# A change to a kernel

A Trainium2 kernel in raw Bass. Each change is traced through the code before it is run; then its result is given, and at the end why.

## The inputs

From the reference program:

~~~python
D_MODEL = 1024
BATCH = 1
SEQ = 2048
DEPTH = 2
DEC_BATCH = 1
DEC_SEQ = 64
PAST_LEN = 1024
CHUNK = 64
Q_BLOCK = 128
EPS = 1e-6
ROPE_BASE = 10000.0
MLA_HEADS = 8
QK_NOPE = 64
QK_ROPE = 32
V_HEAD = 64
Q_LORA = 384
KV_LORA = 256
M_HEADS = 4
M_DK = 64
M_DV = 128
G_HEADS = 8
G_DK = 128
G_DV = 128
CONV_W = 4
MIX_A = MLA_HEADS * V_HEAD + M_HEADS * M_DV
MIX_C = G_HEADS * G_DV
G_CONV_CH = 2 * G_HEADS * G_DK + G_HEADS * G_DV
IN_A_SIZES = (Q_LORA, KV_LORA, QK_ROPE, M_HEADS * M_DK, M_HEADS * M_DK, M_HEADS * M_DV,
              M_HEADS, M_HEADS, M_HEADS * M_DV, MIX_A)
IN_C_SIZES = (G_CONV_CH, G_HEADS, G_HEADS, MIX_C)
IN_A_DIM = sum(IN_A_SIZES)
IN_C_DIM = sum(IN_C_SIZES)
kernel_name = 'hybrid_mla_mlstm_gdn_stream_step'
~~~

The reference program's inputs, by name, type and shape:

~~~text
x_prompt: float32 [1, 2048, 1024]
x_sample: float32 [1, 64, 1024]
c_prompt: float32 [1, 1024]
c_sample: float32 [1, 1024]
cache_kv_latent: float32 [1, 1024, 256]
cache_k_rope: float32 [1, 1024, 32]
state_mlstm_C: float32 [1, 4, 64, 128]
state_mlstm_n: float32 [1, 4, 64]
state_mlstm_m: float32 [1, 4]
state_gdn_S: float32 [1, 8, 128, 128]
state_gdn_conv: float32 [1, 3, 3072]
a_w_ada: float32 [1024, 3072]
a_b_ada: float32 [3072]
a_g_norm: float32 [1024]
a_w_in: float32 [1024, 3240]
a_g_q_a: float32 [384]
a_w_q_b: float32 [384, 8, 96]
a_g_kv_a: float32 [256]
a_w_kv_b: float32 [256, 8, 128]
a_b_i: float32 [4]
a_b_f: float32 [4]
a_g_out: float32 [4, 128]
a_w_out: float32 [1024, 1024]
c_w_ada: float32 [1024, 3072]
c_b_ada: float32 [3072]
c_g_norm: float32 [1024]
c_w_in: float32 [1024, 4112]
c_w_conv: float32 [4, 3072]
c_a_log: float32 [8]
c_dt_bias: float32 [8]
c_g_out: float32 [128]
c_w_out: float32 [1024, 1024]
g_final: float32 [1024]
~~~

## The kernel

This version passes the check below. Parts that the changes do not touch are left out, as marked.

~~~python
from contextlib import ExitStack
import concourse.bass as bass
from concourse import mybir
F32 = mybir.dt.float32
ALU = mybir.AluOpType
ACT = mybir.ActivationFunctionType
AXX = mybir.AxisListType.X
P = 128
D = 1024
SEQ = 2048
DEC = 64
PAST = 1024
KD = D // P
NT = SEQ // P
NP = PAST // P
TS = NT
# ... lines 17 to 26 left out
PROMPT, SAMPLE = 0, 1
CONST_NAMES = ["ident", "upto", "after", "neg", "diag", "ones"]
BATCHES = [[4 * k + j for j in range(4)] for k in range(NT // 4)] + [[TS]]
# ... lines 30 to 44 left out
def tile_rounds(eng, body):
    for t in range(2):
        body(t, t, 0, t + 1)
    with eng.Fori(1, NT // 2 - 1) as i:
        for u in range(2):
            body(i * 2 + u, u, i, i * 2 + u + 1)
    for t in range(NT - 2, NT + 1):
# ... lines 52 to 270 left out
def project_a(nc, io, sc, K):
    with ExitStack() as ctx:
# ... lines 273 to 298 left out
        CA, CC = D // NT, 3 * D // NT
# ... lines 300 to 320 left out
        def slot(name, t):
            s = SLOTS.index(name)
# ... lines 323 to 326 left out
        def _(sp):
            names = list(PARTS)
            for name, (c0, c1) in PARTS.items():
                if name in names[2:]:
                    sp.wait_ge(part_in[names[names.index(name) - 2]], 16)
# ... lines 332 to 342 left out
            def store(t, u, i, nxt):
# ... lines 344 to 358 left out
                if n == P:
# ... lines 360 to 363 left out
                    if not isinstance(t, int) or t < NT - 2:
# ... lines 365 to 367 left out
            for s in (st_c, st_g, st_y, st_v, st_r, st_k, st_q):
                sp.wait_ge(s, 16 * (NT + 1))
            for s in st_ada:
                sp.wait_ge(s, 32 * (NT // 2))
        @block.gpsimd
        def _(pool):
# ... lines 374 to 379 left out
            def body(t, u, i, nxt):
# ... lines 381 to 385 left out
                if not isinstance(t, int) or t <= NT - 2:
                    pool.wait_ge(x_scaled, t + 1)
                if not isinstance(t, int) or t < NT - 2:
                    pool.dma_start(x[u][:, :], io["x_prompt"][bass.ds((t + 2) * P, P), :]).then_inc(x_in[u], 16)
                elif t == NT - 2:
# ... lines 391 to 643 left out
def attend(nc, io, sc, K):
    with ExitStack() as ctx:
# ... lines 646 to 651 left out
        v = sb("v", [P, NT + 1, H * DV])
        q = [sb(f"q{u}", [DQ, H, P]) for u in range(2)]
        prob = [sb(f"prob{u}", [P, SEQ]) for u in range(2)]
        probT = [sb(f"probT{u}", [P, NT, P]) for u in range(4)]
# ... lines 656 to 685 left out
        COLS = (NT + 1) * MH
        free_a, free_b = ps[:, 512:1024], ps[:, 1536:2048]
        upto, ones = (K["consts"][:, CONST_NAMES.index(n), :] for n in ("upto", "ones"))
        def flat(a):
            return a[:, :, :].rearrange("p t h -> p (t h)")
        order = [TS] + list(range(NT))
# ... lines 692 to 697 left out
        def at(t):
            return order.index(t)
# ... lines 700 to 764 left out
        def _(pool):
# ... lines 766 to 789 left out
            pool.wait_ge(o_out, NT + 1)
            pool.dma_start(sc["mix"][SEQ - P:SEQ, 0:512], o_sb[NT % 2][:, :]).then_inc(stored[NT % 2], 16)
            for u in range(2):
                pool.wait_ge(stored[u], 16 * ((NT + 2 - u) // 2))
            pool.wait_ge(m_init_in, 48)
        @block.tensor
        def _(pe):
# ... lines 797 to 877 left out
            for s in STEPS:
# ... lines 879 to 886 left out
                if 0 <= p < N // 2:
                    m = tiles[head(2 * p)[0]]
                    js = list(range(m))[(m + 1) // 2:] if half else list(range(m))[:(m + 1) // 2]
# ... lines 890 to 945 left out
        def _(dve):
            ch = Chain(dve, den_own)
            f, li = K["mif"][:, :, MH:], K["mif"][:, :, 0:MH]
            def gates(s):
# ... lines 950 to 969 left out
                if s == 26:
# ... lines 971 to 975 left out
                    for h in range(MH):
                        ch.link(nc.vector.tensor_tensor_scan(mend[:, 0:NT, h], tot[:, 0:NT, h], lt[:, 0:NT, h], zero[:, :],
                                                             ALU.add, ALU.max))
                    ch.link(nc.vector.tensor_copy(prev[:, 1:NT, :], mend[:, 0:NT - 1, :]))
# ... lines 980 to 1036 left out
def mlstm(nc, io, sc, K):
    with ExitStack() as ctx:
# ... lines 1039 to 1042 left out
        TILES = NT + 1
# ... lines 1044 to 1072 left out
        ident, negm = (K["consts"][:, CONST_NAMES.index(n), :] for n in ("ident", "neg"))
# ... lines 1074 to 1106 left out
        def _(sp):
# ... lines 1108 to 1117 left out
            def store_state(s):
                pre, last = "ps"[s], (NT - 1, TS)[s]
# ... lines 1120 to 1350 left out
                n, u = rows(t), t % RING
                dve.wait_ge(h_rstd, t + 1)
                ch.link(nc.vector.tensor_tensor(hm[:n, :, :], hm[:n, :, :],
                                                ms[:n, 8:12].unsqueeze(2).broadcast_to([n, MH, MV]), ALU.mult))
                dve.wait_ge(rest_in[u], 48 * (t // RING + 1))
                nc.vector.tensor_tensor(mix[u][:n, 512:], hm[:n, :, :].rearrange("p h v -> p (h v)"), g2[u][:n, :],
                                        ALU.mult).then_inc(h_ready, 1)
            def state(t):
                s = which(t)
                done(dve, "CB", t)
                ch.link(nc.vector.tensor_tensor(C[s][:, :, :], C[s][:, :, :],
                                                ex[0:MK, t, 8:12].unsqueeze(2).broadcast_to([MK, MH, MV + 1]), ALU.mult))
                for half, name in enumerate(("CA", "CB")):
                    o, free = take(dve, name, t)
                    nc.vector.tensor_tensor(C[s][:, 2 * half:2 * half + 2, :], C[s][:, 2 * half:2 * half + 2, :],
                                            o[0:MK, 0:2 * (MV + 1)].rearrange("p (h v) -> p h v", v=MV + 1), ALU.add).then_inc(free, 1)
                    used(dve, name, t)
            scaled(0)
            mask(0)
            weigh(0)
            for t in range(TILES):
                if t + 1 < TILES:
                    scaled(t + 1)
                heads(t)
                if t + 1 < TILES:
                    mask(t + 1)
                gated(t)
                state(t)
                if t + 1 < TILES:
                    weigh(t + 1)
                if t == 1:
                    dve.wait_ge(w_in, 48)
                if t >= 1:
                    residual(t - 1, 0)
                    residual(t - 1, 1)
            residual(TS, 0)
            residual(TS, 1)
def project_c(nc, io, sc, K):
    with ExitStack() as ctx:
        def sb(name, shape):
            return ctx.enter_context(nc.sbuf_tensor("d_" + name, shape, F32))
        def sem(name):
            return nc.alloc_semaphore("d_" + name)
        NB = GC // P
        W = 4 * P
        w_in = sb("w_in", [P, KD, W_C])
        AHEAD, FEW = 3, 5
        x = [sb(f"x{u}", [P, D]) for u in range(AHEAD)]
        xn = [sb(f"xn{u}", [P, D]) for u in range(2)]
        xs = sb("xs", [P, 3])
        hT = [sb(f"hT{u}", [P, KD, W]) for u in range(2)]
        past = [sb(f"past{s}", [P, 3, NB]) for s in range(2)]
        prow = sb("prow", [3 * NB, P])
        mrow = sb("mrow", [32, P])
        xb = [sb(f"xb{u}", [P, 3 + W]) for u in range(2)]
        cv = sb("cv", [P, W])
        sl = [sb(f"sl{u}", [P, W]) for u in range(2)]
        junk = sb("junk", [P, P])
        ts = [sb(f"ts{u}", [P, 4, P]) for u in range(2)]
        tz = sb("tz", [P, 512])
        zo = sb("zo", [P, 512])
        pst = [ctx.enter_context(nc.psum_tensor(f"d_pst{i}", [P, 4, P], F32)) for i in range(2)]
        bank = [ctx.enter_context(nc.psum_tensor(f"d_bank{i}", [P, 512], F32)) for i in range(3)]
        tok = [ctx.enter_context(nc.psum_tensor(f"d_tok{i}", [P, 4, P], F32)) for i in range(2)]
        psc = ctx.enter_context(nc.psum_tensor("d_psc", [P, 512], F32))
        filled = [sem(f"filled{b}") for b in range(3)]
        freed = [sem(f"freed{b}") for b in range(3)]
        turned = [sem(f"turned{b}") for b in range(2)]
        turned_out = [sem(f"turned_out{b}") for b in range(2)]
        (past_in, pastT, past_set, past_zero, wconv_half, x_squared, x_mean, x_rstd, x_scaled, xT_done, hT_done) = (
            sem(n) for n in ("past_in", "pastT", "past_set", "past_zero", "wconv_half", "x_squared", "x_mean", "x_rstd",
                             "x_scaled", "xT_done", "hT_done"))
        act_own, mod_set = sem("act_own"), sem("mod_set")
        (headed, tailed, convolved, tanhed, silu_done, z_tanh, own) = (
            sem(n) for n in ("headed", "tailed", "convolved", "tanhed", "silu_done", "z_tanh", "own"))
        tailT, tail_out, tail_stored = sem("tailT"), sem("tail_out"), sem("tail_stored")
        x_in, x_late = ([sem(f"{n}{u}") for u in range(AHEAD)] for n in ("x_in", "x_late"))
        st_t = [sem(f"st_t{u}") for u in range(2)]
        st_s = [sem(f"st_s{u}") for u in range(2)]
        st_z = sem("st_z")
# ... lines 1431 to 1437 stand in the diff
                self.kind, self.r, self.a, self.b = kind, r, a, b
                self.n = DEC if r == 0 else P
                self.tiles = len(ROUNDS[r]) if r is not None else 0
                self.w = self.n * self.tiles
        work, late = [Item("norm", 0), Item("norm", 1, 0), Item("x", 0)], []
        def put_block(r, b):
            turn = Item("turn", r, b)
            turn.block = Item("block", r, b)
            work.append(turn.block)
            late.append(turn)
# ... lines 1448 to 1457 stand in the diff
                rest += [Item("z", q, j, half) for j in range(len(ROUNDS[q])) for half in range(2)] + \
                        [Item("ab", q, j) for j in range(len(ROUNDS[q]))]
            for b in range(NB):
                put_block(r, b)
# ... lines 1462 to 1472 stand in the diff
            if r == 1 or r == len(ROUNDS) - 1:
                work += rest
                rest = []
        work += late + [Item("tails", len(ROUNDS) - 1)]
        blocks = [w for w in work if w.kind == "block"]
        turns = [w for w in work if w.kind == "turn"]
        xs_items = [w for w in work if w.kind == "x"]
        norms = [w for w in work if w.kind == "norm"]
        zs = [w for w in work if w.kind == "z"]
        banked = [w for w in work if w.kind in ("block", "z", "ab")]
        for group in (blocks, turns, xs_items, norms, zs):
            for k, w in enumerate(group):
                w.k = k
        for k, w in enumerate(banked):
            w.bank, w.held = k % 3, k // 3 + 1
        wide = [w for w in turns if w.a < 2 * GH]
        tokens = [w for w in turns if w.a >= GH]
        for k, w in enumerate(tokens):
            w.v = k
        for w in wide:
            w.stored = sum(1 for y in wide if y.k % 2 == w.k % 2 and y.k <= w.k)
        rounds_x = {r: sum(len(ROUNDS[y]) for y in range(r + 1)) for r in range(len(ROUNDS))}
        block = ctx.enter_context(nc.Block())
        def load_x(eng, k):
            t, u = xtiles[k], k % AHEAD
            eng.dma_start(x[u][:rows(t), :], sc["x1"][t * P:t * P + rows(t), :]).then_inc((x_in if k < FEW else x_late)[u], 16)
# ... lines 1499 to 1505 stand in the diff
        @block.sync
        def _(sp):
            sp.dma_start(prow[:, :], io["state_gdn_conv"].rearrange("j (b p) -> (j b) p", p=P)).then_inc(past_in, 16)
            for s in range(2):
                sp.dma_start(mrow[16 * s:16 * s + 16, :], sc["ada"][s, 0:2 * D].rearrange("(b p) -> b p", p=P)).then_inc(past_in, 16)
            for k in range(AHEAD):
                load_x(sp, k)
            load_w(sp, 0)
            for k in range(AHEAD, FEW):
                sp.wait_ge(x_scaled, k - AHEAD + 1)
                load_x(sp, k)
            for w in work:
                if w.kind == "z":
                    row = ROUNDS[w.r][w.a] * P
                    sp.wait_ge(freed[w.bank], w.held)
                    sp.dma_start(sc["z"][row:row + w.n, w.b * 512:(w.b + 1) * 512], zo[:w.n, :]).then_inc(st_z, 16)
                if w.kind != "turn":
                    continue
                t0 = ROUNDS[w.r][0]
                if w.a < 2 * GH:
                    u = w.k % 2
                    sp.wait_ge(silu_done, w.k + 1)
                    dst = sc["g_qT" if w.a < GH else "g_kT"][t0:t0 + w.tiles, :, w.a % GH, 0:w.n]
                    sp.dma_start(dst.rearrange("j c n -> c j n"),
                                 sl[u][:, 0:w.w].rearrange("c (j n) -> c j n", n=w.n)).then_inc(st_s[u], 16)
                if w.a >= GH:
                    u = w.v % 2
                    sp.wait_ge(turned_out[u], w.v // 2 + 1)
                    dst = sc["qkv"][t0 * P:t0 * P + w.w, w.a * P:(w.a + 1) * P]
                    sp.dma_start(dst.rearrange("(j p) c -> p j c", p=w.n), ts[u][:w.n, 0:w.tiles, :]).then_inc(st_t[u], 16)
            for u in range(2):
                sp.wait_ge(st_t[u], 16 * len(tokens[u::2]))
                sp.wait_ge(st_s[u], 16 * sum(1 for w in wide if w.k % 2 == u))
            sp.wait_ge(st_z, 16 * len(zs))
        @block.gpsimd
        def _(pool):
            nc.gpsimd.memset(past[PROMPT][:, :, :], 0.0).then_inc(past_zero, 1)
            pool.wait_ge(past_zero, 1)
            for w in work:
                if w.kind == "norm":
                    n = w.n
                    pool.wait_ge(x_mean, w.k + 1)
                    nc.gpsimd.tensor_tensor(xs[:n, 2:3], xs[:n, 1:2], K["expo"][:n, 0:1], ALU.pow).then_inc(x_rstd, 1)
                    if FEW <= w.k + AHEAD < len(xtiles):
                        pool.wait_ge(x_scaled, w.k + 1)
                        load_x(pool, w.k + AHEAD)
                elif w.kind == "block":
                    u = w.k % 2
                    if w.k >= 2:
                        pool.wait_ge(convolved, w.k - 1)
                    if w.a == 0 and w.r == 0:
                        pool.wait_ge(past_set, 1)
                    ends = past[SAMPLE if w.r == 0 else PROMPT][:, :, w.a]
                    nc.gpsimd.tensor_copy(xb[u][:, 0:3], ends).then_inc(headed, 1)
                    pool.wait_ge(freed[w.bank], w.held)
                    pool.wait_ge(headed, w.k + 1)
                    nc.gpsimd.tensor_copy(ends, xb[u][:, w.w:w.w + 3]).then_inc(tailed, 1)
                    pool.wait_ge(tailed, w.k + 1)
        @block.tensor
        def _(pe):
            pe.wait_ge(past_in, 48)
            nc.tensor.transpose(psc[:, 128:160], mrow[:, :], ident[0:32, 0:32])
            nc.tensor.transpose(psc[:, 0:3 * NB], prow[:, :], ident[0:3 * NB, 0:3 * NB]).then_inc(pastT, 1)
            for w in work:
                n = w.n
                if w.kind in ("block", "z", "ab"):
                    if w.r == 0:
                        pe.wait_ge(w_sem[w.a // 4 if w.kind == "block" else -1], 16)
                    if w.held > 1:
                        pe.wait_ge(freed[w.bank], w.held - 1)
                    o = bank[w.bank]
                if w.kind == "x":
                    pe.wait_ge(x_scaled, w.k + 1)
                    for k in range(KD):
                        if k % 4 == 0 and w.k > 0:
                            pe.wait_ge(hT_done, 2 * w.k - 1 + k // 4)
                        mm = nc.tensor.transpose(pst[k // 4][:, k % 4, :n], xn[w.k % 2][:n, k * P:(k + 1) * P], ident[:n, :n])
                        if k % 4 == 3:
                            mm.then_inc(xT_done, 1)
                elif w.kind == "block":
                    if w.a == 0:
                        pe.wait_ge(hT_done, 2 * rounds_x[w.r])
                    for k in range(KD):
                        mm = nc.tensor.matmul(o[:, 0:w.w], w_in[:, k, w.a * P:(w.a + 1) * P], hT[w.r % 2][:, k, 0:w.w],
                                              start=(k == 0), stop=(k == KD - 1))
                    mm.then_inc(filled[w.bank], 1)
                elif w.kind in ("z", "ab"):
                    c0, width = (GC + 16 + w.b * 512, 512) if w.kind == "z" else (GC, 16)
                    for k in range(KD):
                        mm = nc.tensor.matmul(o[:n, 0:width], hT[w.r % 2][:, k, w.a * P:w.a * P + n],
                                              w_in[:, k, c0:c0 + width], start=(k == 0), stop=(k == KD - 1))
                    mm.then_inc(filled[w.bank], 1)
                elif w.kind == "turn":
                    if w.a >= GH:
                        u = w.v % 2
                        pe.wait_ge(silu_done, w.k + 1)
                        if w.v >= 2:
                            pe.wait_ge(turned_out[u], w.v // 2)
                        for j in range(w.tiles):
                            mm = nc.tensor.transpose(tok[u][:n, j, :], sl[w.k % 2][:, j * n:(j + 1) * n], ident)
                        mm.then_inc(turned[u], 1)
                elif w.kind == "tails":
                    pe.wait_ge(past_set, 1)
                    pe.wait_ge(tailed, 1 + max(b.k for b in blocks if (b.r == 0) == (w.r == 0)))
                    if w.r > 0:
                        pe.wait_ge(tail_out, 1)
                    nc.tensor.transpose(psc[0:3 * NB, 0:P], past[SAMPLE if w.r == 0 else PROMPT][:, :, :].rearrange("p j b -> p (j b)"),
                                        ident).then_inc(tailT, 1)
        @block.scalar
        def _(act):
            ch = Chain(act, act_own)
            tails = 0
            for w in work:
                n = w.n
                if w.kind == "norm":
                    if w.k > 0:
                        act.wait_ge(x_mean, w.k)
# ... lines 1623 to 1630 stand in the diff
                elif w.kind == "x":
                    s = SAMPLE if w.r == 0 else PROMPT
                    if w.k == 0:
                        act.wait_ge(mod_set, 2)
                    for k in range(KD):
                        if k % 4 == 0:
                            act.wait_ge(xT_done, 2 * w.k + 1 + k // 4)
                        ins = nc.scalar.activation(hT[w.r % 2][:, k, w.a * P:w.a * P + n], pst[k // 4][:, k % 4, :n],
                                                   ACT.Identity, bias=K["shift"][:, 1, k, s:s + 1],
                                                   scale=K["scale"][:, 1, k, s:s + 1])
                        if k % 4 == 3:
                            ins.then_inc(hT_done, 1)
                elif w.kind == "block":
                    u = w.k % 2
                    if w.k in LOAD_AT:
                        load_w(act, LOAD_AT[w.k])
                    act.wait_ge(filled[w.bank], w.held)
                    if w.k >= 2:
                        act.wait_ge(silu_done, w.k - 1)
                        act.wait_ge(tailed, w.k - 1)
                    nc.scalar.activation(xb[u][:, 3:3 + w.w], bank[w.bank][:, 0:w.w], ACT.Copy).then_inc(freed[w.bank], 1)
                    act.wait_ge(convolved, w.k + 1)
                    act.wait_ge(tailed, w.k + 1)
                    nc.scalar.activation(xb[u][:, 3:3 + w.w], cv[:, 0:w.w], ACT.Tanh).then_inc(tanhed, 1)
                elif w.kind == "z":
                    act.wait_ge(filled[w.bank], w.held)
                    if w.k >= 1:
                        z = zs[w.k - 1]
                        act.wait_ge(freed[z.bank], z.held)
                    nc.scalar.activation(tz[:n, :], bank[w.bank][:n, :], ACT.Tanh, scale=0.5).then_inc(z_tanh, 1)
                elif w.kind == "turn" and w.a >= GH:
                    u = w.v % 2
                    act.wait_ge(turned[u], w.v // 2 + 1)
                    if w.a < 2 * GH:
                        for j in range(w.tiles):
                            t = ROUNDS[w.r][j]
                            ch.link(nc.scalar.activation(junk[:n, :], tok[u][:n, j, :], ACT.Square, accum_out=K["ss"][:n, t, w.a - GH:w.a - GH + 1]))
                    if w.v >= 2:
                        act.wait_ge(st_t[u], 16 * (w.v // 2))
                    nc.scalar.activation(ts[u][:n, 0:w.tiles, :], tok[u][:n, 0:w.tiles, :], ACT.Copy).then_inc(turned_out[u], 1)
                elif w.kind == "tails":
                    if tails:
                        act.wait_ge(tail_stored, 16)
                    tails += 1
                    act.wait_ge(tailT, tails)
                    nc.scalar.activation(prow[:, :], psc[0:3 * NB, 0:P], ACT.Copy).then_inc(tail_out, 1)
                    act.wait_ge(tail_out, tails)
                    out = io["s_conv" if w.r == 0 else "p_conv"]
                    act.dma_start(out.rearrange("j (b p) -> (j b) p", p=P), prow[:, :]).then_inc(tail_stored, 16)
            act.wait_ge(tail_stored, 32)
        @block.vector
        def _(dve):
            ch = Chain(dve, own)
            nc.vector.tensor_scalar(K["wconv"][:, :], K["wconv"][:, :], 0.5, None, ALU.mult).then_inc(wconv_half, 1)
            dve.wait_ge(pastT, 1)
            mt = psc[:, 128:160].rearrange("p (s b) -> p b s", s=2)
            nc.vector.tensor_copy(K["shift"][:, 1, :, :], mt[:, 0:8, :]).then_inc(mod_set, 1)
            nc.vector.scalar_tensor_tensor(K["scale"][:, 1, :, :], mt[:, 8:16, :], 1.0,
                                           K["cols"][:, 75:83].unsqueeze(2).broadcast_to([P, 8, 2]), ALU.add, ALU.mult).then_inc(mod_set, 1)
            nc.vector.tensor_copy(past[SAMPLE][:, :, :], psc[:, 0:3 * NB].rearrange("p (j b) -> p j b", b=NB)).then_inc(past_set, 1)
            dve.wait_ge(wconv_half, 1)
            for w in work:
                n = w.n
                if w.kind == "norm":
                    dve.wait_ge(x_squared, w.k + 1)
                    nc.vector.tensor_scalar(xs[:n, 1:2], xs[:n, 0:1], EPS, None, ALU.add).then_inc(x_mean, 1)
                    dve.wait_ge(x_rstd, w.k + 1)
                    nc.vector.tensor_scalar(xn[w.k % 2][:n, :], x[w.k % AHEAD][:n, :], xs[:n, 2:3], None, ALU.mult).then_inc(x_scaled, 1)
                elif w.kind == "block":
                    u = w.k % 2
                    if w.k >= 1:
                        dve.wait_ge(silu_done, w.k)
                    dve.wait_ge(headed, w.k + 1)
                    dve.wait_ge(freed[w.bank], w.held)
                    tap = [K["wconv"][:, j * NB + w.a:j * NB + w.a + 1] for j in range(CW)]
                    ch.link(nc.vector.tensor_scalar(cv[:, 0:w.w], xb[u][:, 0:w.w], tap[0], None, ALU.mult))
                    for j in range(1, CW):
                        ins = nc.vector.scalar_tensor_tensor(cv[:, 0:w.w], xb[u][:, j:j + w.w], tap[j],
                                                             cv[:, 0:w.w], ALU.mult, ALU.add)
                        if j < CW - 1:
# ... lines 1711 to 1727 left out
                elif w.kind == "ab":
                    dve.wait_ge(filled[w.bank], w.held)
                    t = ROUNDS[w.r][w.a]
# ... lines 1731 to 1831 left out
def local(nc, io, sc, K):
    with ExitStack() as ctx:
# ... lines 1834 to 1838 left out
        TILES = NT + 1
# ... lines 1840 to 1843 left out
        u16 = sb("u16", [P, NT + 1, 2 * GH])
        soft = sb("soft", [P, NT + 1, 2 * GH])
        lr = sb("lr", [P, NT + 1, GH])
        lb = sb("lb", [P, NT + 1, GH])
        Gc = sb("Gc", [P, NT + 1, GH])
# ... lines 1849 to 1861 left out
        order.append(("qq", TILES - 1))
# ... lines 1863 to 2030 left out
        def _(dve):
            ch = Chain(dve, own)
            NTH = [P, NT + 1, GH]
# ... lines 2034 to 2076 left out
def recur(nc, io, sc, K):
    with ExitStack() as ctx:
# ... lines 2079 to 2083 left out
        TILES = NT + 1
# ... lines 2085 to 2161 left out
        def _(sp):
# ... lines 2163 to 2201 left out
            for t in range(TILES):
                if t - 4 in FIRST:
                    k = FIRST.index(t - 4)
# ... lines 2205 to 2221 left out
            store_state(PROMPT, NT - 1)
# ... lines 2223 to 2343 left out
        def _(act):
# ... lines 2345 to 2376 left out
            for t in range(TILES):
# ... lines 2378 to 2400 left out
                if t - 3 in FIRST:
                    solver.turn(act, FIRST.index(t - 3))
# ... lines 2403 to 2533 left out
def build(nc, io):
# ... lines 2535 to 2538 left out
    with ExitStack() as ctx:
# ... lines 2540 to 2542 left out
        sc = {"ym": scratch("ym", (T, S_W)), "v": scratch("v", (T, H * DV)), "kT": scratch("kT", (DQ, H, T)),
# ... lines 2544 to 2546 left out
              "g_T": scratch("g_T", ((NT + 1) * 32, 1024)), "g_TTd": scratch("g_TTd", ((NT + 1) * 32, 1024))}
        for name in ("g_kT", "g_qT", "g_aT", "g_nA"):
            sc[name] = scratch(name, (NT + 1, P, GH, P))
        sc["g_D"] = scratch("g_D", (NT + 1, 32, 1024))
        K = {}
        T1 = NT + 1
# ... lines 2553 to 2583 left out
def shape_tables():
# ... lines 2585 to 2597 left out
    return consts, np.ascontiguousarray(cs.reshape(NT + 1, P, DR).transpose(1, 0, 2).reshape(P, -1))
# ... lines 2599 to 2614 left out
~~~

## The check

Each version is built for the chip and then run in the instruction-level simulator with its race detector on. The run must end, and the outputs must be finite and agree with the reference within bounds. A version can fail by a data race, a semaphore race, a deadlock, NaN or inf, wrong values, a read of memory that it has not written, or a refusal by the build. The simulator fills memory that was never written with NaN and refuses most reads of bytes that still belong to an earlier tile.

## Change 1, to the kernel above

~~~diff
--- before.py
+++ after.py
@@ -1431,7 +1431,7 @@
         ident = K["consts"][:, 0, :]
         parts = [(c, c + 4 * P) for c in range(0, GC, 4 * P)] + [(GC, W_C)]
         w_sem = [sem(f"w_in{j}") for j in range(len(parts))]
-        ROUNDS = [[TS]] + [list(range(r, r + 4)) for r in range(0, NT, 4)]
+        ROUNDS = [[TS], [0, 1]] + [list(range(r, r + 4)) for r in range(2, NT - 2, 4)] + [[NT - 2, NT - 1]]
         xtiles = [t for r in ROUNDS for t in r]
         class Item:
             def __init__(self, kind, r, a=0, b=0):
@@ -1448,10 +1448,11 @@
             while len(late) > (2 if r <= 1 else 1):
                 work.append(late.pop(0))
         for j in range(4):
-            if j < 3:
+            if j + 1 < len(ROUNDS[1]):
                 work.append(Item("norm", 1, j + 1))
             put_block(0, j)
-            work.append(Item("x", 1, j))
+            if j < len(ROUNDS[1]):
+                work.append(Item("x", 1, j))
         rest = []
         for r in range(1, len(ROUNDS)):
             for q in (0, 1) if r == 1 else (r,):
@@ -1462,11 +1463,12 @@
                 if r == 1 and b + 4 < NB:
                     put_block(0, b + 4)
                 starts, ends = (range(19, 23), range(20, 24)) if r == 1 else (range(3, 19, 5), range(5, 21, 5))
-                if r + 1 < len(ROUNDS) and b in ends:
+                following = len(ROUNDS[r + 1]) if r + 1 < len(ROUNDS) else 0
+                if b in ends and ends.index(b) < following:
                     work.append(Item("x", r + 1, ends.index(b)))
-                if r + 1 < len(ROUNDS) and b in starts:
+                if b in starts and starts.index(b) < following:
                     work.append(Item("norm", r + 1, starts.index(b)))
-                if b % 2 == 1 and (r > 1 or b > 8):
+                if rest and b % 2 == 1 and (r > 1 or b > 8):
                     work.append(rest.pop(0))
                 if r == 1 and b == 22:
                     work.append(Item("tails", 0))
@@ -1499,7 +1501,7 @@
         def x_loaded(eng, k):
             same = [j for j in range(len(xtiles)) if j % AHEAD == k % AHEAD and j <= k and (j < FEW) == (k < FEW)]
             eng.wait_ge((x_in if k < FEW else x_late)[k % AHEAD], 16 * len(same))
-        LOAD_AT = {4: 2, 8: 3, 11: len(parts) - 1, 17: 4, 24: 5}
+        LOAD_AT = {1: 1, 4: 2, 8: 3, 11: len(parts) - 1, 17: 4, 24: 5}
         def load_w(eng, j):
             c0, c1 = parts[j]
             eng.dma_start(w_in[:, :, c0:c1], io["c_w_in"][:, c0:c1].rearrange("(k p) n -> p k n", p=P)).then_inc(w_sem[j], 16)
@@ -1623,8 +1625,6 @@
                     if w.k > 1:
                         act.wait_ge(xT_done, 2 * (w.k - 1))
                     x_loaded(act, w.k)
-                    if w.k == FEW - 1:
-                        load_w(act, 1)
                     nc.scalar.activation(xn[w.k % 2][:n, :], x[w.k % AHEAD][:n, :], ACT.Square, scale=float(D) ** -0.5,
                                          accum_out=xs[:n, 0:1]).then_inc(x_squared, 1)
                     act.wait_ge(x_squared, w.k + 1)
~~~

### Trace

1. The hunks in order.
   - `ROUNDS` becomes `[[16],[0,1],[2..5],[6..9],[10..13],[14,15]]`: six rounds and still 17 tiles. It alters widths `w.w`, `hT[r % 2]`, and every count taken from `work`.
   - The prologue makes norms and x items only for the tiles of round 1.
   - The later rounds make norm and x items by `following`, and `rest.pop(0)` is guarded.
   - `LOAD_AT` gains `1: 1`, on `w_in` part 1 and `w_sem[1]`.
   - The `load_w(act, 1)` at norm `FEW - 1` goes; no wait goes with it.

2. The head of `work` by hand: norm0, norm1, x0, norm2, block(0,0), x1, block(0,1), x2, block(0,2), turn(0,0), block(0,3), turn(0,1). Round 1 then interleaves block(1,b) with block(0,b+4) for b = 0..19. At b=19 norm3 comes; at 20, x3 then norm4; at 21, x4, norm5; at 22, x5, norm6, tails 0; at 23, x6. In rounds 2 and 3, norms stand at b = 3, 8, 13, 18 and x at 5, 10, 15, 20. In round 4 `following` is 2, so norm15 is at 3, x15 at 5, norm16 at 8, x16 at 10. In round 5 `following` is 0. All 17 tiles get one norm and one x, in matching order.

3. Can the `xn` pair be overwritten early or lock up? Norm k waits `xT_done >= 2*(k-1)`, so x0..x(k-2) must stand earlier. Norm2 needs x0, norm3 needs x1, norm4 needs x2, norm16 needs x14 (round 3, b=20); all do. Each x k waits `x_scaled >= k+1` and its norm is earlier. No cycle here.

4. Are the `x` loads still in step? SP loads k = 0, 1, 2, then k = 3 after `x_scaled >= 1` and k = 4 after 2, before its store loop. Norm0 and norm1 need nothing from SP's later work. Pool at norm2 waits `x_scaled >= 3` and loads 5 into `x[2]`; at norm13 it loads 16. Norm4 waits `x_in[1] >= 32` (k = 1 and 4), norm5 `x_late[2] >= 16`. Load 3 is issued only after norm0 finished, hence after ACT passed its 16, so two DMAs in flight never share a semaphore. The late use of norm3 and norm4 only leaves data waiting.

5. Is weight part 1 there before the first reader? Block indices: (0,0..3) are 0..3, (1,0) is 4, (0,4) is 5. ACT issues `load_w(act, 1)` at block 1; PE waits `w_sem[1] >= 16` at block 5. At the old place, norm4, it would now come after b=20, so the move is what avoids the cycle. Round 1 has no wait of its own: (1,4) is block 12, after (0,4) waited. Part 2 is issued at block 4 and first read by (0,8), block 13; part 3 at 8 for (0,12), block 21; part 4 at 17 for block 29; part 5 at 24 for block 37. Part 6 is issued at 11 and first used by z(0,0,0), after block 23 at b=9. Each part is issued once into its own columns.

6. Do z and ab items run out or survive too long? Round 1: `rest` is 2+1 for round 0 and 4+2 for round 1, 9 in all. Pops at b = 9, 11, ..., 23 take 8, and the last, ab(1,1), is added after b=23. Rounds 2, 3, 4 each have 12 entries and 12 odd b. Round 5 has 6, popped by b=11, where the guard stops an empty pop.

7. Does an x item overwrite `hT` still needed? x3 (round 2) writes `hT[0]` at b=20. Round 0's readers are block(0,23) at b=19 and z/ab at b = 9, 11, 13. PE transposes for x3 follow them on its queue, and ACT writes after `xT_done`. The Trainium skill's TensorE page states that matmuls start and complete in program order, so that increment covers the earlier reads. x7 (round 3) writes `hT[1]` at round 2, b=5, after ab(1,1). x15 (round 5) writes `hT[1]` in round 4, after round 3's twelve pops. No early overwrite.

8. Does PE see complete `hT`? `rounds_x` is 1, 3, 7, 11, 15, 17. Block(1,0) waits 6, after x2; block(2,0) waits 14, after x6; block(5,0) waits 34, after x16. Round 1 reads columns 0:256, exactly those x1 and x2 wrote; the unwritten 256:512 are first read in round 3, when x7..x10 have filled them.

9. Do 256-wide blocks carry the convolution history rightly? Pool copies `xb[u][:, w.w:w.w+3]`, i.e. 256:259, the last three values of a buffer starting at offset 3. Round 2 takes them from `past[PROMPT]`, after `tailed` was waited. The ACT copy covers 3:259 and taps read at most 3:259. Buffer reuse is by block index (`silu_done >= k-1`, `convolved >= k-1`), not by width. No unwritten columns are read.

10. Do stores and transposes fit two tiles? Round 1 token rows are 0:256, with `ts[:, 0:2, :]`; round 5 rows 1792:2048. `g_qT[t0:t0+tiles]` takes 0:2 and 14:16. Totals use `len(tokens)`, `wide`, `zs`, so the final waits follow. Turns remain first in, first out, so turn k still matches block k's `sl[k % 2]`.

11. Do the rotated banks keep order? `w.bank = k % 3` is recomputed over the new list. PE waits `freed[bank] >= held-1` before filling, and ACT's block and z reads and DVE's ab read wait `filled >= held`. An ACT release (block) and a later release in the same bank are thus separated by PE's next fill, so each value has one increment behind it. Lines 1711 to 1727 hold the last silu steps and DVE's z part, with the `sl` and `zo` waits; they are left out, and nothing printed ties them to four tiles.

12. Tails 0 at b=22 follows block(0,23); the last tails waits on block index 143. Both precede in `work`. `act.wait_ge(tail_stored, 32)` still matches two stores.

13. Weighing: no fault was found. The riskiest access is the read of `w_in` part 1 at block 5, closed by `LOAD_AT` issuing it at block 1 against `w_sem[1]`; next is x3's overwrite of `hT[0]`, closed by `xT_done` behind PE's queue. Only the unseen DVE lines leave doubt. The forecast is a pass.

Verdict before the run: it passes the check (chance of passing: 91 in 100).

### Result

The version passed the check.

## Why change 1 passed

A near version deadlocked:

~~~text
DeadlockException: Deadlock detected!
simulate(): machine quiescent with 9 timeline(s) still parked — deadlock:
  Core 0: PE waits for ACT, ACT waits for PE.
  The program has branches, so an instruction said to be still to come may never run.
  Core 0: PE is stuck at I-13106 (EventSemaphore, just before kernel.py:1591): d_w_in1 (Sem145) is 0 and must be >= 16. ACT I-15985 (DMACopy, kernel.py:1507) would add 16, but comes 260 instructions after I-15544, where ACT is stuck.
[cut]
~~~

From that version to this one:

~~~diff
--- before.py
+++ after.py
@@ -1502,5 +1502,5 @@
             same = [j for j in range(len(xtiles)) if j % AHEAD == k % AHEAD and j <= k and (j < FEW) == (k < FEW)]
             eng.wait_ge((x_in if k < FEW else x_late)[k % AHEAD], 16 * len(same))
-        LOAD_AT = {4: 2, 8: 3, 11: len(parts) - 1, 17: 4, 24: 5}
+        LOAD_AT = {1: 1, 4: 2, 8: 3, 11: len(parts) - 1, 17: 4, 24: 5}
         def load_w(eng, j):
             c0, c1 = parts[j]
@@ -1626,6 +1626,4 @@
                         act.wait_ge(xT_done, 2 * (w.k - 1))
                     x_loaded(act, w.k)
-                    if w.k == FEW - 1:
-                        load_w(act, 1)
                     nc.scalar.activation(xn[w.k % 2][:n, :], x[w.k % AHEAD][:n, :], ACT.Square, scale=float(D) ** -0.5,
                                          accum_out=xs[:n, 0:1]).then_inc(x_squared, 1)
~~~

The easiest place to break was the issue point of weight part 1. PE takes `pe.wait_ge(w_sem[w.a // 4 if w.kind == "block" else -1], 16)` when `w.r == 0`, so block(0,4), block index 5, needs `w_sem[1]` at 16. In the old schedule norm 4 stood before block(0,2), and `if w.k == FEW - 1: load_w(act, 1)` issued the part in time. With `[0, 1]` as round 1, the prologue creates only norms 1 and 2 for that round, and norm 4 moves to b = 20 of round 1, far behind block index 5.

The near version kept the load there. Its message says PE waits for `d_w_in1`, which is 0 and must be 16, while the ACT `DMACopy` that would add 16 comes 260 instructions after the place where ACT is stuck. ACT is likely at `act.wait_ge(filled[w.bank], w.held)` for that same block; the message does not name that wait. This is a cycle on two in-order queues, by the code and the message.

`LOAD_AT = {1: 1, ...}` keys the load to block index 1, four blocks ahead of its reader. The other parts are issued at blocks 4, 8, 17 and 24 for readers at 13, 21, 29 and 37. Part 6 is issued at block 11, before the first z item, which follows block 23.

The trace in hindsight. Step 5 decided it: block(0,4) is index 5, the load stands at block 1, and norm 4 now falls at b = 20, which is the cycle that the near version's message reports. The recount agrees: 17 tiles, 144 blocks, 9 round-0 and round-1 z/ab entries with 8 popped in the loop, and `hT_done` waits of 6, 14 and 34. Step 11 rests on left-out lines for the `sl` and `zo` waits; the pass settles that doubt for the simulator, not for the chip.

To carry over. When a work list is regrouped, recount where each load keyed to an item's index now falls against the first wait on its semaphore; a load tied to a norm item can slide behind a block that needs it.
